# A change to a kernel

A Trainium2 kernel in raw Bass. Each change is traced through the code before it is run; then its result is given, and at the end why.

## The inputs

From the reference program:

~~~python
D_MODEL = 1024
BATCH = 1
SEQ = 256
DEPTH = 2
GRID_W = 64
CTX_LEN = 256
QBLK = 128
ROPE_THETA = 10000.0
EPS = 1e-6
POOL_GROUPS = 4
POOL_CH = 64
POOL_DIM = POOL_GROUPS * POOL_CH
POOL_WINDOWS = (2, 4, 8, 16)
HEAD_DIM = 64
GQA_HEADS = 12
GQA_KV_HEADS = 4
GQA_GROUP = GQA_HEADS // GQA_KV_HEADS
GQA_Q_DIM = GQA_HEADS * HEAD_DIM
GQA_KV_DIM = GQA_KV_HEADS * HEAD_DIM
L0_IN = POOL_DIM + GQA_Q_DIM + 2 * GQA_KV_DIM
L0_MIX = POOL_DIM + GQA_Q_DIM
MLA_HEADS = 8
MLA_NOPE = 64
MLA_ROPE = 32
MLA_QK = MLA_NOPE + MLA_ROPE
MLA_V = 64
MLA_Q_LORA = 384
MLA_KV_LORA = 256
NA_HEADS = 8
NA_HEAD_DIM = 64
NA_DIM = NA_HEADS * NA_HEAD_DIM
NA_ROWS = 8
NA_COLS = 16
L1_IN = MLA_Q_LORA + MLA_KV_LORA + MLA_ROPE + 3 * NA_DIM
L1_MIX = MLA_HEADS * MLA_V + NA_DIM
FFN_DIM = -(-8 * D_MODEL // (3 * 256)) * 256
D_MIX = D_MODEL
GLA_HEADS = 4
GLA_DK = 64
GLA_DV = 128
GLA_QK = GLA_HEADS * GLA_DK
GLA_WIDTH = GLA_HEADS * GLA_DV
GLA_LOWRANK = 16
GLA_TAU = 16.0
GLA_CHUNK = 64
def setup_inputs(seed=0):
    out = dict(first_inputs(seed))
    for name, value in second_inputs(seed + 1).items():
        if name != "x":
            out[name + "_2"] = value
    return out
def setup_inputs(seed=0):
    import zlib
    import numpy as np
    out = dict(_drawn_inputs(seed))
    spreads = {}
    factors = {'l0_norm_mix': 2.675,
     'l0_pool_scale': 2.695,
     'l0_q_gain': 8.0,
     'l0_k_gain': 8.0,
     'l1_norm_mix': 7.551,
     'l1_mla_q_a_gain': 8.0,
     'l1_mla_kv_a_gain': 6.71,
     'l1_mla_q_gain': 8.0,
     'l1_mla_k_gain': 8.0,
     'l1_na_q_gain': 8.0,
     'l1_na_k_gain': 8.0,
     'l1_na_rpb': 8.0,
     'norm1_w_2': 4.784,
     'gla_a_b_2': 4.927,
     'gla_norm_w_2': 8.0,
     'conv_b_2': 30.759,
     'ssd_norm_w_2': 31.259,
     'norm2_w_2': 3.755,
     'final_norm_w_2': 8.113,
     'd_skip_2': 8.0}
    for name, (base, spread) in spreads.items():
        noise = np.random.default_rng([zlib.crc32(name.encode()), seed]).standard_normal(out[name].shape)
        drawn = base * np.exp(spread * noise) if base else spread * noise
        out[name] = jnp.asarray(drawn.astype(out[name].dtype))
    for name, factor in factors.items():
        out[name] = (out[name] * factor).astype(out[name].dtype)
    return out
~~~

## The kernel

This version passes the check below. Parts that the changes do not touch are left out, as marked.

~~~python
import itertools
from contextlib import ExitStack
import numpy as np
import concourse.bass as bass
from concourse import mybir
F32 = mybir.dt.float32
BF16 = mybir.dt.bfloat16
F32R = mybir.dt.float32r
I32 = mybir.dt.int32
ALU = mybir.AluOpType
ACT = mybir.ActivationFunctionType
AX = mybir.AxisListType
D, T, PB = 1024, 256, 128
# ... lines 14 to 16 left out
SLOT, SLOTS = KD * WC, 4
# ... lines 18 to 51 left out
        self.sem = ctx.enter_context(nc.semaphore(name))
        self.base = 0
    def at(self, n):
        return self.base + n
# ... lines 56 to 59 left out
class Signals:
    def __init__(self, sig):
# ... lines 62 to 84 left out
        self.hi_gu = sig("hi_gate_up")
        self.hi_d = sig("hi_down")
# ... lines 87 to 94 left out
        self.ht_kept = sig("turned_kept")
        self.tok_turned, self.tok_hi, self.tok_lo = sig("tokens_turned"), sig("tokens_hi"), sig("tokens_lo")
        self.got_hi, self.got_lo = sig("gathered_hi"), sig("gathered_lo")
        self.hi_kept, self.lo_kept = sig("gathered_hi_kept"), sig("gathered_lo_kept")
        self.lo_kept_act, self.picked = sig("gathered_lo_kept_act"), sig("tokens_picked")
        self.put_turned, self.put_kept = sig("put_turned"), sig("put_kept")
        self.spread, self.spread_kept = sig("gates_spread"), sig("gates_spread_kept")
        self.ht_odd, self.scales = sig("turned_odd_kept"), sig("modulation_scales")
        self.bank_done, self.tail_added = sig("ffn_bank_done"), sig("ffn_tail_added")
# ... lines 104 to 109 stand in the diff
        self.la_product, self.la_made, self.softplus = sig("decay_product"), sig("decay_sum"), sig("decay_softplus")
        self.la_final, self.cums, self.decays = sig("decay_log"), sig("decay_cums"), sig("chunk_decays")
        self.decays_kept, self.bb_kept, self.ex_made = sig("chunk_decays_kept"), sig("cum_kept"), sig("rest_made")
        self.exps = sig("gla_exps")
        self.x8_made, self.dt_log, self.da_made = sig("dt_sum"), sig("dt_log"), sig("dt_made")
        self.conv_made, self.xb_made, self.xb_turned = sig("conv_made"), sig("conv_silu"), sig("conv_turned")
        self.xh_kept, self.cum_made, self.cum_kept = sig("x_tokens"), sig("ssd_cums"), sig("ssd_cums_kept")
        self.el_made, self.xdt_made, self.xdt2_made = sig("ssd_exps"), sig("x_dt"), sig("x_dt_rest")
        self.seg_made, self.seg_kept, self.seg_exp = sig("seg_rows"), sig("seg_kept"), sig("seg_exps")
# ... lines 119 to 138 left out
class Chain:
    def __init__(self, nc, ctx, name):
        self.sem = ctx.enter_context(nc.semaphore(name))
        self.n = 0
    def __call__(self, eng, ins):
        self.n += 1
        ins.then_inc(self.sem, 1)
# ... lines 146 to 150 left out
def build(nc, ctx, d, out):
# ... lines 152 to 157 left out
    X, XC = sb("x_sb", [PB, 2, D]), sb("ctx_sb", [PB, 2, D])
    XN = sb("normed_or_mix", [PB, 4, D])
    HT = sb("turned", [PB, KD, 512])
    P = sb("projected", [PB, 4 * L1N])
    RING = sb("weights", [PB, SLOTS, SLOT])
    AUX = sb("aux", [PB, 4096])
# ... lines 164 to 189 left out
    def sig(name):
        return Signal(nc, ctx, name)
    dve_step, act_step = Chain(nc, ctx, "dve_step"), Chain(nc, ctx, "act_step")
# ... lines 193 to 195 left out
    front_used, back_used = sig("slot_front_used"), sig("slot_back_used")
# ... lines 197 to 199 left out
    S = Signals(sig)
# ... lines 201 to 229 left out
    place = Place()
    def load_front(sp, src, n):
        s = n % SLOTS
        w = min(PART, src.shape[1])
        sp.dma_start(RING[:, s, 0:w], src[:, 0:w]).then_inc(front_in[s].sem, 16)
    def load_back(sp, src, n):
        s = n % SLOTS
        w = src.shape[1]
        if w > PART:
            sp.dma_start(RING[:, s, PART:w], src[:, PART:w]).then_inc(back_in[s].sem, 16)
        else:
            sp.sem_inc(back_in[s].sem, 16)
    def feed(sp, lo, hi):
        hi = min(hi, len(plan))
        n = lo
        while n < hi:
# ... lines 246 to 251 left out
            def front(m, src):
                if m >= SLOTS:
                    sp.wait_ge(front_used.sem, m - SLOTS + 1)
                load_front(sp, src, m)
            def back(m, src):
                if m >= SLOTS:
                    sp.wait_ge(back_used.sem, m - SLOTS + 1)
                load_back(sp, src, m)
            r = 0
            if run >= 2 * SLOTS and n >= SLOTS:
# ... lines 262 to 264 left out
                with sp.Fori(0, groups) as g:
                    for j in range(SLOTS):
                        sp.wait_ge(front_used.sem, g * SLOTS + (n + lag + j - SLOTS + 1))
                        load_front(sp, item(g * SLOTS + (i + lag + j)), n + lag + j)
                        sp.wait_ge(back_used.sem, g * SLOTS + (n + j - SLOTS + 1))
                        load_back(sp, item(g * SLOTS + (i + j)), n + j)
                r = groups * SLOTS
                for j in range(r + lag, run):
                    front(n + j, d[name][i + j])
                    back(n + j - lag, d[name][i + j - lag])
            else:
                for j in range(run):
                    front(n + j, d[name][i + j])
                    if j >= lag:
                        back(n + j - lag, d[name][i + j - lag])
            for j in range(run - lag, run):
                back(n + j, d[name][i + j])
            n += run
    def arrived(eng, n):
        eng.wait_ge(front_in[n % SLOTS].sem, 16 * (n // SLOTS + 1))
        eng.wait_ge(back_in[n % SLOTS].sem, 16 * (n // SLOTS + 1))
    def release(eng):
        eng.sem_inc(front_used.sem, 1)
        eng.sem_inc(back_used.sem, 1)
# ... lines 289 to 316 left out
    def ada_products(pe, n, between=None, ahead=()):
        a = place.n
        def rows(i):
            arrived(pe, a + i)
            if i >= 2:
                pe.wait_ge(S.ada_kept.sem, S.ada_kept.at(i - 1))
            for turn_ in range(KD // strips):
                for j in range(strips):
                    k = turn_ * strips + j
                    mm = pe.matmul(PS[32 * j:32 * (j + 1), 5 + i % 2, 0:WC], CS[:, k, :],
                                   RING[:, (a + i) % SLOTS, k * WC:(k + 1) * WC],
# ... lines 328 to 330 left out
        for i in range(n):
            if i + 1 < n:
                rows(i + 1)
            if i == 0 and between is not None:
# ... lines 335 to 344 left out
    def keep_rows(act, i):
# ... lines 346 to 349 left out
        act.activation(adar[:, i % 2, :], PS[:, 5 + i % 2, 0:WC], ACT.Copy).then_inc(S.ada_kept.sem, 1)
    def keep_cols(act, i):
        c = plan[place.n + i][1]
        act.wait_ge(S.ada_cols.sem, S.ada_cols.at(i + 1))
        act.activation(ada[:, c * per:(c + 1) * per, :],
                       PS[:, 7, 0:4 * per].rearrange("p (m c) -> p m c", c=4)[:, :, 0:3],
                       ACT.Copy).then_inc(S.ada_out.sem, 1)
# ... lines 357 to 359 left out
    def ada_bias(dve, n, at=None):
        c = plan[place.n if at is None else at][1]
# ... lines 362 to 364 left out
    def ada_done(n):
        place.n += n
# ... lines 367 to 369 left out
    def ada_row(pe, i, at=None):
        at = place.n if at is None else at
        arrived(pe, at + i)
        if i >= 4:
            pe.wait_ge(S.ada_out.sem, S.ada_out.at(i - 1))
        for turn_ in range(KD // strips):
            for j in range(strips):
                k = turn_ * strips + j
                mm = pe.matmul(ada_bank(i)[32 * j:32 * (j + 1), 0:WC], CS[:, k, :],
                               RING[:, (at + i) % SLOTS, k * WC:(k + 1) * WC],
# ... lines 380 to 387 left out
    def ada_row_kept(act, i):
# ... lines 389 to 392 left out
        act.activation(adar[:, i % 2, :], ada_bank(i)[:, 0:WC], ACT.Copy).then_inc(S.ada_kept.sem, 1)
    def ada_cols_kept(act, i, at=None):
        c = plan[(place.n if at is None else at) + i][1]
        act.wait_ge(S.ada_cols.sem, S.ada_cols.at(i + 1))
        act.activation(ada[:, c * per:(c + 1) * per, :],
                       ada_bank(i)[:, WC:WC + 4 * per].rearrange("p (m c) -> p m c", c=4)[:, :, 0:3],
                       ACT.Copy).then_inc(S.ada_out.sem, 1)
    def feed_batch(block, n):
        @block.sync
        def _(sp):
            feed(sp, place.n + SLOTS, place.n + n + SLOTS)
# ... lines 404 to 427 left out
    def keep_gate(act, g, gates):
        act.wait_ge(S.gate_made.sem, S.gate_made.at(g + 1))
        act.activation(gates[g][0], PS[:, 2 * g:2 * g + 2, :].rearrange("p a n -> p (a n)"),
                       ACT.Copy).then_inc(S.gate_kept.sem, 1)
    def modulate(streams, norm, rows=None, batch=0, gates=(), own=False, begin=(), loads=()):
# ... lines 433 to 436 left out
        with nc.Block() as block:
            @block.sync
            def _(sp):
                feed(sp, place.n + SLOTS, place.n + batch + SLOTS)
# ... lines 441 to 445 left out
            def _(act):
# ... lines 447 to 461 left out
                if rows is not None and not begin:
# ... lines 463 to 476 left out
                for b in range(0, nb, 2):
                    act.activation(XN[:, b, :], xs[b], ACT.Copy, scale=r[:, b:b + 1]).then_inc(S.ready.sem, 1)
# ... lines 479 to 495 left out
                if rows is not None and not begin:
# ... lines 497 to 564 left out
        if rows is not None and not begin:
            rows_in.done(16)
    def turn(src, tiles, nb, dst, scale=None):
        with nc.Block() as block:
# ... lines 569 to 575 left out
            def _(dve):
                for k in range(tiles):
                    dve.wait_ge(S.turned.sem, S.turned.at(k + 1))
                    if scale is None:
# ... lines 580 to 583 left out
    def linear(src, kt, n, blocks, store):
        a = place.n
# ... lines 586 to 588 left out
        with nc.Block() as block:
# ... lines 590 to 593 left out
            def _(pe):
                for q, (i, c0, w, b) in enumerate(jobs):
                    slot = (a + i) % SLOTS
                    if q == 0 or jobs[q - 1][0] != i:
                        arrived(pe, a + i)
                    if q >= 8:
                        pe.wait_ge(S.evacuated.sem, S.evacuated.at(q - 7))
                    for k in range(kt):
                        mm = pe.matmul(PS[:, q % 8, 0:w], src(k)[:, b * PB:(b + 1) * PB],
                                       RING[:, slot, k * w:(k + 1) * w], start=(k == 0), stop=(k == kt - 1))
# ... lines 604 to 613 left out
        place.n += len(ch)
    def split_linear(toks, h_hi, h_lo, room, cols, blocks, store, src=None, beside=None, gates=(), nb=0, turned=None,
                     residual=None):
        a, first, per_group = place.n, 2 * len(gates), KD // 2
# ... lines 618 to 620 left out
        if src is None:
# ... lines 622 to 629 left out
        flat = RING[:, :, :].rearrange("p s n -> p (s n)")
# ... lines 631 to 633 left out
        with nc.Block() as block:
            if beside is not None:
# ... lines 636 to 677 left out
            def _(act):
                for i in range(total):
                    for p in range(per_group):
# ... lines 681 to 683 left out
                        if p % 2 == 0:
                            arrived(act, a + 2 * i + p // 2)
                        if q >= len(pieces):
                            act.wait_ge(S.piece_used.sem, S.piece_used.at(q - len(pieces) + 1))
                        act.activation(hi_piece(i, p), raw(flat, i, p), ACT.Copy).then_inc(S.w_hi.sem, 1)
                        for k in range(2 * p, 2 * p + 2) if i == 0 else ():
                            if nb:
                                act.wait_ge(S.turned.sem, S.turned.at(k + 1))
                            act.activation(h_hi(k), src(k), ACT.Copy).then_inc(S.h_hi.sem, 1)
# ... lines 693 to 698 left out
            def _(dve):
                def lows(i):
                    for p in range(per_group):
# ... lines 702 to 705 left out
                        dve.tensor_tensor(raw(RINGR, i, p), raw(flat, i, p), hi_piece(i, p).bitcast(F32),
                                          ALU.subtract).then_inc(S.w_lo.sem, 1)
                        for k in range(2 * p, 2 * p + 2) if i == 0 else ():
                            dve.wait_ge(S.h_hi.sem, S.h_hi.at(k + 1))
                            dve.tensor_tensor(h_lo(k), src(k), h_hi(k).bitcast(F32), ALU.subtract).then_inc(S.h_lo.sem, 1)
# ... lines 711 to 732 left out
        place.n += 2 * total
# ... lines 734 to 736 left out
    def add_gated(x):
        def store(dve, ps, b, c0, w):
            t = AUX[:, 3072 + b % 2 * 512:3072 + b % 2 * 512 + w]
# ... lines 740 to 742 left out
    xnf = XN[:, :, :].rearrange("p a b -> p (a b)")
    spot = lambda i, n=1: (xnf[:, i * 512:(i + n) * 512] if i < 8 else
                           AUX[:, (i - 8) * 512:(i - 8 + n) * 512]).bitcast(BF16)
    gu = [[spot(6 * p + 2 * h, 2) for h in range(2)] for p in range(2)]
    down = [[spot(6 * p + 4 + h) for h in range(2)] for p in range(2)]
    split = [[[gu[p][h][:, w * D:(w + 1) * D] for h in range(2)] for w in range(2)] + [down[p]] for p in range(2)]
# ... lines 749 to 753 left out
    def cast_hi(act, which, j, n, free=True):
        a = place.n
        s = (a + j) % SLOTS
        act.wait_ge((back_in if which else front_in)[s].sem, (n - j) * (16 // SLOTS) + 16 * ((a + j) // SLOTS + 1))
        if which == 0:
            if free:
                act.wait_ge(S.up_done.sem, n + S.up_done.at(1))
            act.activation(gu[parity(j)][0], RING[:, s, 0:2 * D], ACT.Copy).then_inc(S.hi_gu.sem, 1)
        else:
            act.wait_ge(S.down_done.sem, n + S.down_done.at(1))
            act.activation(split[parity(j)][2][0], RING[:, s, 2 * D:3 * D], ACT.Copy).then_inc(S.hi_d.sem, 1)
    def make_lo(dve, which, j, n):
        s = (place.n + j) % SLOTS
        if which == 0:
            dve.wait_ge(S.hi_gu.sem, n + S.hi_gu.at(1))
            dve.tensor_tensor(gu[parity(j)][1], RING[:, s, 0:2 * D], gu[parity(j)][0],
                              ALU.subtract).then_inc(front_used.sem, 1)
        else:
            dve.wait_ge(S.hi_d.sem, n + S.hi_d.at(1))
            dve.tensor_tensor(split[parity(j)][2][1], RING[:, s, 2 * D:3 * D], split[parity(j)][2][0],
                              ALU.subtract).then_inc(back_used.sem, 1)
    def up_products(pe, j, n, hid, width, h_hi, h_lo, by_half=False):
        if by_half:
            pe.wait_ge(S.w_lo.sem, S.w_lo.at(1))
        else:
            pe.wait_ge(front_used.sem, n + (place.n + 1))
        pe.wait_ge(S.act_done.sem, n + S.act_done.at(1))
        for w in range(2):
            if by_half and w:
                pe.wait_ge(front_used.sem, place.n + 1)
# ... lines 784 to 790 left out
    def down_products(pe, j, n, outs, start=False, stop=False, each=None):
        pe.wait_ge(back_used.sem, n + (place.n + 1))
# ... lines 793 to 795 left out
        for b, banks in outs:
            o = slice(b * PB, (b + 1) * PB)
            for h, bank in enumerate(banks):
# ... lines 799 to 802 left out
                if each is not None and bank != outs[-1][1][-1]:
# ... lines 804 to 809 left out
    def gate_of(dve, j, n, hid, width, gate=None):
# ... lines 811 to 815 left out
        if gate is not None:
# ... lines 817 to 823 left out
        dve.tensor_tensor(hid_hl[p][1][:, 0:width], f, hid_hl[p][0][:, 0:width],
                          ALU.subtract).then_inc(S.act_done.sem, 1)
    def ffn_done(n):
        place.n += n
        for s in (S.up_done, S.down_done, S.act_done, S.prod):
            s.done(n + 2)
        for s in (S.silu_done, S.act_hi, S.hi_gu, S.hi_d):
            s.done(n)
    def ffn_parts(x, f, o, gates=None, gate=GB, first=0, ada_at=None, ada_n=0):
        a, n = place.n, f // PB * (NE if gates is not None else 1)
# ... lines 834 to 840 left out
        def products(pe):
# ... lines 842 to 851 left out
            up(0, 0, gates is None)
# ... lines 853 to 864 left out
                act.wait_ge(S.tail_added.sem, S.tail_added.at(i + 1))
                part_square(act, first + i // 2, i % 2, x[:, i // 2, i % 2 * 512:(i % 2 + 1) * 512])
        def silus(act):
            for half in halves:
                act.activation(h_hi[:, half, :], h[:, half, :], ACT.Copy).then_inc(S.h_hi.sem, 1)
            if gates is None:
                act.wait_ge(front_in[place.n % SLOTS].sem, 16 * (place.n // SLOTS + 1))
                act.activation(gu[0][0][:, 0:D], RING[:, place.n % SLOTS, 0:D], ACT.Copy).then_inc(S.w_hi.sem, 1)
                act.activation(gu[0][0][:, D:2 * D], RING[:, place.n % SLOTS, D:2 * D],
# ... lines 874 to 881 stand in the diff
                for j in range(SLOTS):
                    silu_of(act, j, g * SLOTS + j, hid, T)
                    cast_hi_loop(act, 0, j + 2, g, 0)
                    cast_hi_loop(act, 1, j + 1, g, 0)
            for c in range(rounds * SLOTS, n):
                silu_of(act, c, c, hid, T)
                if c + 2 < n:
                    cast_hi(act, 0, c + 2, c + 2)
                if c + 1 < n:
                    cast_hi(act, 1, c + 1, c + 1)
            squares(act)
        def gating(dve):
            dve.sem_inc(S.act_done.sem, 2)
            dve.sem_inc(S.prod.sem, 2)
            for i, half in enumerate(halves):
                dve.wait_ge(S.h_hi.sem, S.h_hi.at(i + 1))
                dve.tensor_tensor(h_lo[:, half, :], h[:, half, :], h_hi[:, half, :],
                                  ALU.subtract).then_inc(S.h_lo.sem, 1)
            if gates is None:
                dve.wait_ge(S.w_hi.sem, S.w_hi.at(1))
                dve.tensor_tensor(gu[0][1][:, 0:D], RING[:, place.n % SLOTS, 0:D], gu[0][0][:, 0:D],
                                  ALU.subtract).then_inc(S.w_lo.sem, 1)
                dve.wait_ge(S.hi_gu.sem, S.hi_gu.at(1))
                dve_step(dve, dve.tensor_tensor(gu[0][1][:, D:2 * D], RING[:, place.n % SLOTS, D:2 * D],
# ... lines 906 to 913 stand in the diff
                with dve.Fori(0, rounds) as g:
                    for j in range(SLOTS):
                        gate_of(dve, j, g * SLOTS + j, hid, T)
                        make_lo(dve, 0, j + 2, g * SLOTS + (j + 2))
                        make_lo(dve, 1, j + 1, g * SLOTS + (j + 1))
                for c in range(rounds * SLOTS, n):
                    gate_of(dve, c, c, hid, T)
                    if c + 2 < n:
                        make_lo(dve, 0, c + 2, c + 2)
                    if c + 1 < n:
                        make_lo(dve, 1, c + 1, c + 1)
            else:
                fc = f // PB
                def steps(e, j, c, more=2):
                    gate_of(dve, j, c, hid, T, gates[:, bass.ds(e, 1), :].rearrange("p o t -> p (o t)"))
                    if more > 1:
                        make_lo(dve, 0, j + 2, c + 2)
                    if more > 0:
                        make_lo(dve, 1, j + 1, c + 1)
# ... lines 933 to 953 left out
    def cast_hi_loop(act, which, j, g, before):
        a = place.n
# ... lines 956 to 959 left out
        if which == 0:
            act.wait_ge(S.up_done.sem, n + S.up_done.at(1))
            act.activation(gu[parity(j)][0], RING[:, s, 0:2 * D], ACT.Copy).then_inc(S.hi_gu.sem, 1)
        else:
            act.wait_ge(S.down_done.sem, n + S.down_done.at(1))
            act.activation(split[parity(j)][2][0], RING[:, s, 2 * D:3 * D], ACT.Copy).then_inc(S.hi_d.sem, 1)
    def ffn(x, f, o, gate=GB, first=0):
        a, n, beside = place.n, f // PB, 2
        place.n += beside
# ... lines 969 to 984 left out
            sg.done(beside)
        for sg in (S.h_hi, S.h_lo):
            sg.done(2)
        for sg in (S.w_hi, S.w_lo):
            sg.done(1)
        S.bank_done.done(3)
        S.tail_added.done(4)
    def moe_parts(he_hi, he_lo, put_t, fc, turn_put, keep_put):
        a, n = place.n, fc * NE
# ... lines 994 to 1000 stand in the diff
        gate_col = lambda k: ADA[:, 3, 5 * KD + k, 2:3]
        gated = lambda k: (HT[:, k // 2, k % 2 * T:(k % 2 + 1) * T], PS[:, k // 2, k % 2 * T:(k % 2 + 1) * T])
        def hid(c, w, width=CAP, at=0):
            return PS[:, 6 + c // 2 % 2, w * 2 * CAP + at:w * 2 * CAP + at + width]
        def products(pe):
            def up(e, j, c, m):
                pe.wait_ge(front_used.sem, c + (a + 1))
                pe.wait_ge(S.act_done.sem, m + S.act_done.at(1))
                hi, lo = gu4[j % SLOTS]
# ... lines 1010 to 1017 left out
            def down(j, c, m, start=False, stop=False):
                pe.wait_ge(back_used.sem, c + (a + 1))
                pe.wait_ge(S.act_done.sem, m + S.act_done.at(3))
                hi, lo = (hid_hl[j // 2 % 2][h][:, j % 2 * CAP:(j % 2 + 1) * CAP] for h in range(2))
                w_hi, w_lo = down4[j % SLOTS]
                for h, bank in enumerate((4, 5)):
                    t, o = slice(h * 512, (h + 1) * 512), PS[0:CAP, bank, :]
                    pe.matmul(o, hi, w_hi[:, t], start=start, stop=False)
                    pe.matmul(o, hi, w_lo[:, t], start=False, stop=False)
                    mm = pe.matmul(o, lo, w_hi[:, t], start=False, stop=stop)
                mm.then_inc(S.down_done.sem, 1)
# ... lines 1029 to 1034 left out
            def four(e, g, first=False, ahead=True, begins=False, ends=False):
                c, m = e * fc + g * SLOTS, e * (fc // 2) + 2 * g
                for i in range(2):
# ... lines 1038 to 1041 left out
                    for j in (2 * i, 2 * i + 1):
                        down(j, c + j, m + i, start=begins and j == 0, stop=ends and j == SLOTS - 1)
# ... lines 1044 to 1072 left out
        def silus(act):
            def gate_up(j, c, free=True):
                act.wait_ge(front_in[slot(j)].sem, (c - j) * (16 // SLOTS) + 16 * ((a + j) // SLOTS + 1))
                if free:
                    act.wait_ge(S.up_done.sem, c + S.up_done.at(-1))
                act.activation(gu4[j % SLOTS][0], RING[:, slot(j), 0:2 * D], ACT.Copy).then_inc(S.hi_gu.sem, 1)
            def down(j, c, free=True):
                act.wait_ge(back_in[slot(j)].sem, (c - j) * (16 // SLOTS) + 16 * ((a + j) // SLOTS + 1))
                if free:
                    act.wait_ge(S.down_done.sem, c + S.down_done.at(-1))
                act.activation(down4[j % SLOTS][0], RING[:, slot(j), 2 * D:3 * D], ACT.Copy).then_inc(S.hi_d.sem, 1)
            def silu_pair(i, m):
                act.wait_ge(S.up_done.sem, 2 * m + S.up_done.at(4))
                act.wait_ge(S.prod.sem, m + S.prod.at(1))
                act.activation(silu[i % 2][:, 0:2 * CAP], hid(2 * i, 0, 2 * CAP), ACT.Silu).then_inc(S.silu_done.sem, 1)
            def product_hi(i, m):
                act.wait_ge(S.prod.sem, m + S.prod.at(3))
# ... lines 1090 to 1097 stand in the diff
            keep_put(act)
            for i in range(2):
                silu_pair(i, i)
                for j in (2 * i + 2, 2 * i + 3):
                    gate_up(j + 2, j + 2)
                    if j % 2 == 0:
                        product_hi(i, i)
                    down(j, j, j >= SLOTS)
            with act.Fori(1, n // SLOTS - 1) as g:
                for i in range(2):
                    silu_pair(i, 2 * g + i)
                    for j in (2 * i + 2, 2 * i + 3):
                        gate_up(j + 2, g * SLOTS + (j + 2))
                        if j % 2 == 0:
                            product_hi(i, 2 * g + i)
                        down(j, g * SLOTS + j)
            for i in range(2):
# ... lines 1115 to 1117 left out
                for j in (2 * i + 2, 2 * i + 3):
                    if i == 0:
                        down(j, n - SLOTS + j)
            act.wait_ge(expert_out.sem, 1)
            for k in range(4, KD):
                act.activation(gated(k)[0], gated(k)[1], ACT.Copy, scale=gate_col(k)).then_inc(S.ht_odd.sem, 1)
# ... lines 1124 to 1126 left out
        def gating(dve):
            def gate_up(j, c):
                dve.wait_ge(S.hi_gu.sem, c + S.hi_gu.at(1))
                dve.tensor_tensor(gu4[j % SLOTS][1], RING[:, slot(j), 0:2 * D], gu4[j % SLOTS][0],
                                  ALU.subtract).then_inc(front_used.sem, 1)
            def down(j, c):
                dve.wait_ge(S.hi_d.sem, c + S.hi_d.at(1))
                dve.tensor_tensor(down4[j % SLOTS][1], RING[:, slot(j), 2 * D:3 * D], down4[j % SLOTS][0],
                                  ALU.subtract).then_inc(back_used.sem, 1)
            def gate_pair(i, m, between=lambda: None):
# ... lines 1137 to 1142 left out
                dve.tensor_tensor(lo, f, hi, ALU.subtract).then_inc(S.act_done.sem, 1)
            def keep_output(e):
                dve.wait_ge(S.down_done.sem, e * fc + S.down_done.at(fc + 2))
                dve.tensor_copy(oe[0:CAP, :], PS[0:CAP, 4:6, :].rearrange("p a n -> p (a n)")).then_inc(expert_kept.sem, 1)
            def four(c, m, kept=None):
                for i in range(2):
                    gate_pair(i, m + i, lambda: gate_up(2 * i + 4, c + (2 * i + 4)))
                    if i == 0 and kept is not None:
                        keep_output(kept)
                    down(2 * i + 2, c + (2 * i + 2))
                    gate_up(2 * i + 5, c + (2 * i + 5))
# ... lines 1154 to 1161 stand in the diff
            with dve.Fori(0, loops) as g:
                four(g * SLOTS, 2 * g)
            with dve.Fori(1, NE - 1) as e:
                four(e * fc, e * (fc // 2), kept=e - 1)
                with dve.Fori(1, loops) as g:
                    four(e * fc + g * SLOTS, e * (fc // 2) + 2 * g)
            e = NE - 1
            four(e * fc, e * (fc // 2), kept=e - 1)
            with dve.Fori(1, loops - 1) as g:
                four(g * SLOTS + e * fc, 2 * g + e * (fc // 2))
            for i in range(2):
                gate_pair(i, n // 2 - 2 + i)
                for j in (2 * i + 2, 2 * i + 3):
                    if i == 0:
                        down(j, n - SLOTS + j)
# ... lines 1177 to 1188 left out
    def head_norm(jobs, batch=0, pool=None, tables=None):
        at, spots = 0, []
# ... lines 1191 to 1196 left out
        with nc.Block() as block:
            if batch:
                feed_batch(block, batch)
                @block.tensor
                def _(pe):
                    if pool is not None:
# ... lines 1203 to 1205 left out
            def _(dve):
                if tables is not None:
# ... lines 1208 to 1218 left out
                for i, (v, gain, tmp, post) in enumerate(jobs):
                    dve_step(dve, dve.tensor_tensor(v, v, r[:, spots[i]].unsqueeze(2).broadcast_to(list(v.shape)),
                                                    ALU.mult))
                    if gain is not None:
                        dve_step(dve, dve.tensor_tensor(v, v, gain, ALU.mult))
                    if post is not None:
                        post(dve)
                if pool is not None:
# ... lines 1227 to 1230 left out
            def _(act):
                if pool is not None:
# ... lines 1233 to 1245 left out
        if pool is not None:
            pool[3]()
        if tables is not None:
            rows_in.done(16)
    def rope(dve, v, b, tab, tmp):
# ... lines 1251 to 1261 left out
        dve_step(dve, dve.tensor_tensor(x1, t[0], t[1], ALU.subtract))
        dve_step(dve, dve.tensor_tensor(x2, t[2], t[3], ALU.add))
    def attention(pairs, steps, scale, turns, qk_of, v_of, pt_of, out_of, bias_of=None):
# ... lines 1265 to 1284 left out
        with nc.Block() as block:
# ... lines 1286 to 1339 left out
            def _(dve):
                def top_of(t, i):
# ... lines 1342 to 1346 left out
                    if bias_of is not None:
# ... lines 1348 to 1351 left out
                    dve.tensor_scalar(nm, m, -1.0 if bias_of is not None else -scale, None,
# ... lines 1353 to 1373 left out
            def _(act):
                def keep_turn(slot):
                    for g in slots.get(slot, ()):
                        parts, to = groups[g]
                        act.wait_ge(S.kq_turned.sem, S.kq_turned.at(g + 1))
                        act.activation(to, PS[0:to.shape[0], turn_bank(g), 0:to.shape[1]],
                                       ACT.Copy).then_inc(S.kq_kept.sem, 1)
                def exp(t, i):
# ... lines 1382 to 1388 left out
                    act.activation(probs[t % 2][i][:, 0:nk], PS[:, t % 2 * 2 + i, 0:nk], ACT.Exp, bias=small(40, u),
                                   scale=1.0 if bias_of is not None else scale,
                                   accum_out=small(48, u)).then_inc(S.expd.sem, 1)
                def copy_p(t, i):
# ... lines 1393 to 1396 left out
                    act.activation(pt_of(p, s, i)[:, :, b, :],
                                   PS[:, 4 + i, 0:kb * PB].rearrange("p (j q) -> p j q", j=kb),
                                   ACT.Copy).then_inc(S.p_copied.sem, 1)
# ... lines 1400 to 1421 left out
    pool_m = AUX[:, 0:2048].rearrange("p (k g t) -> p k g t", k=2, g=4)
    pool_w = EX[0:64, 0:256]
    dT = EX[0:64, 512:2560].rearrange("p (g t) -> p g t", g=4)
    modulate([(X, 0, 0, 0), (XC, 0, 0, 1)], col("n_mix", 0, KD), rows=0, batch=6, own=True,
             begin=((X[:, :, :], "x", x_in), (XC[:, :, :], "ctx", x_in), (MKG[:, :], "mask_gla", const_in),
                    (ROPE[:, :, :, :], "rope", const_in), (AUX[:, 0:2048], "pool_m", const_in),
# ... lines 1428 to 1453 left out
    def pool_copies(act):
        for g in range(4):
            act.wait_ge(S.made.sem, S.made.at(g + 1))
            act.activation(dT[:, g, :], PS[0:64, g, :], ACT.Copy).then_inc(S.evacuated.sem, 1)
# ... lines 1458 to 1465 left out
    xnf_, auf = XN[:, :, :].rearrange("p a b -> p (a b)"), AUX[:, :]
# ... lines 1467 to 1480 left out
    def store_both(dve, ps, b, c0, w):
        g, x = (GB, X) if b < 2 else (EX, XC)
        t = AUX[:, 3072 + b % 2 * 512:3072 + b % 2 * 512 + w]
        dve_step(dve, dve.tensor_tensor(t, ps, g[:, c0:c0 + w], ALU.mult))
        return dve.tensor_tensor(x[:, b % 2, c0:c0 + w], x[:, b % 2, c0:c0 + w], t, ALU.add)
    split_linear(512, all_tokens(XNR), all_tokens(HTR), PR[:, :], groups_of("l0_w_out"), lambda c0: range(4), store_both, src=ht,
                 residual=lambda b: (X, XC)[b // 2][:, b % 2, :], gates=[(gate_row, 0, 2, 0), (ctx_gate, 0, 2, 1)])
    checkpoint(nc, "l0_mix", X)
    modulate([(X, 0, 3, 0), (XC, 0, 3, 1)], col("n_ffn", 0, KD), batch=1,
             gates=[(gate_row, 0, 5, 0), (ctx_gate, 0, 5, 1)])
    ffn(X, F0, 0)
    ffn(XC, F0, T, ctx_gate, first=2)
    checkpoint(nc, "l0", X)
    checkpoint(nc, "l0c", XC)
    p1 = P[:, :].rearrange("p (b n) -> p b n", b=4)
    modulate([(X, 1, 0, 0), (XC, 1, 0, 1)], col("n_mix", KD, KD), rows=1, batch=1, own=True,
             loads=((AUX[:, :], d["na_bias"]), (EX[:, 4608:5120], d["na_mask"])))
    def mask_bias(pool):
        pool.wait_ge(const_in.sem, 96)
        for h in range(8):
            o = AUX[:, h * 512:(h + 1) * 512]
# ... lines 1502 to 1537 left out
    bias = AUX[:, :].rearrange("p (h b k) -> p h b k", h=8, b=2)
    mixT = XC[:, :, :].rearrange("p a b -> p (a b)").rearrange("p (k t) -> p k t", k=KD)
# ... lines 1540 to 1562 left out
    U = XC[:, :, :].rearrange("p a b -> p (a b)")[:, 0:6 * 259].rearrange("p (c t) -> p c t", c=6)
# ... lines 1564 to 1566 left out
    la, bb, eb, enb, ex, qe, ke, kt = (AUX[:, i * 512:(i + 1) * 512].rearrange("p (b n) -> p b n", b=2)
# ... lines 1568 to 1580 left out
    W = hx[:, 1920:3968].rearrange("p (u h i) -> p u h i", u=4, h=4)
# ... lines 1582 to 1590 left out
    sc4 = [AUX[:, i * 512:(i + 1) * 512] for i in range(2)]
    h8 = lambda v: v.rearrange("p (h w) -> p h w", h=8)
    def scan_mixer(layer, batch):
# ... lines 1594 to 1596 left out
        with nc.Block() as block:
# ... lines 1598 to 1727 left out
            def _(dve):
# ... lines 1729 to 1734 left out
                def conv(c):
                    dve_step(dve, dve.tensor_scalar(acc[:, c, :], U[:, c, 0:T], cw(c, 0), None, ALU.mult))
                    for k in range(1, 4):
                        ins = dve.scalar_tensor_tensor(out=acc[:, c, :], in0=U[:, c, k:k + T], scalar=cw(c, k),
                                                       in1=acc[:, c, :], op0=ALU.mult, op1=ALU.add)
                        if k < 3:
                            dve_step(dve, ins)
                    ins.then_inc(M.conv_made.sem, 1)
# ... lines 1743 to 1750 left out
                dve.scalar_tensor_tensor(out=la[:, :, :], in0=la[:, :, :], scalar=0.0, in1=enb[:, :, :], op0=ALU.min,
                                         op1=ALU.subtract).then_inc(M.la_final.sem, 1)
# ... lines 1753 to 1761 left out
                dve.tensor_tensor(ex[:, :, :], PS[:, 3, :].rearrange("p (b n) -> p b n", b=2), bb[:, :, :],
                                  ALU.subtract).then_inc(M.ex_made.sem, 1)
                dve.wait_ge(M.cum_made.sem, M.cum_made.at(1))
                dve_step(dve, dve.tensor_copy(cum, PS[:, 4, 0:16].rearrange("p (b h) -> p b h", b=2)))
                dve.tensor_tensor(el, PS[:, 4, 16:32].rearrange("p (b h) -> p b h", b=2), cum,
                                  ALU.subtract).then_inc(M.cum_kept.sem, 1)
# ... lines 1768 to 1777 left out
                for u in range(4):
                    b, g = u // 2, u % 2
                    dve.wait_ge(M.seg_made.sem, M.seg_made.at(u + 1))
                    for h in range(4):
                        ins = dve.scalar_tensor_tensor(out=seg[:, u, h, :], in0=PS[:, 5 + u % 2, h * PB:(h + 1) * PB],
                                                       scalar=cum[:, b, 4 * g + h:4 * g + h + 1], in1=negm,
                                                       op0=ALU.subtract, op1=ALU.add)
                    ins.then_inc(M.seg_kept.sem, 1)
# ... lines 1786 to 1794 left out
                for h in range(4):
                    dve.wait_ge(M.st_made.sem, M.st_made.at(4 + h + 1))
                    dve_step(dve, dve.tensor_copy(st[:, h, 0, :], PS[0:64, 2 + h, 0:PB]))
                    for c in (1, 2):
                        ins = dve.scalar_tensor_tensor(
                            out=st[:, h, c, :], in0=st[:, h, c - 1, :], scalar=dec[:, 4 * h + c:4 * h + c + 1],
                            in1=PS[0:64, 2 + h, c * PB:(c + 1) * PB], op0=ALU.mult, op1=ALU.add)
                        if c == 1:
                            dve_step(dve, ins)
                    ins.then_inc(M.st_kept.sem, 1)
                dve.wait_ge(M.cb_made.sem, M.cb_made.at(1))
                for b in range(2):
                    dve.wait_ge(M.seg_exp.sem, M.seg_exp.at(2 * b + 2))
                    for g in range(2):
                        sc = PS[:, 6 - 5 * g, b * PB:(b + 1) * PB].unsqueeze(1).broadcast_to([PB, 4, PB])
                        ins = dve.tensor_tensor(W[:, 2 * b + g, :, :], seg[:, 2 * b + g, :, :], sc, ALU.mult)
                    ins.then_inc(M.w_made.sem, 1)
# ... lines 1812 to 1847 left out
            def _(act):
# ... lines 1849 to 1875 left out
                for b in range(2):
                    act.wait_ge(M.xb_turned.sem, M.xb_turned.at(b + 1))
                    act.activation(xh[:, b, :], PS[:, 5 + b, :], ACT.Copy).then_inc(M.xh_kept.sem, 1)
                act.wait_ge(M.xb_turned.sem, M.xb_turned.at(3))
                act.activation(btok, PS[:, 1, 0:PB], ACT.Copy).then_inc(M.xh_kept.sem, 1)
# ... lines 1881 to 1883 left out
                for h in range(4):
                    act.wait_ge(M.qk_turned.sem, M.qk_turned.at(h + 1))
                    act.activation(qkT[:, h, :], PS[0:64, (0, 2, 3, 4)[h], :], ACT.Copy).then_inc(M.qk_kept.sem, 1)
# ... lines 1887 to 1897 left out
                for b in range(2):
                    ins = act.activation(off, y[:, b, :], ACT.Square, accum_out=y_ss[:, b:b + 1])
                    if b == 0:
                        act_step(act, ins)
                ins.then_inc(M.y_squared.sem, 1)
# ... lines 1903 to 1908 left out
    for layer in range(2):
# ... lines 1910 to 1912 left out
        def store2(dve, ps, b, c0, w):
            if c0 < CONV:
                ins = dve.tensor_copy(tokens[:, b, c0:min(c0 + w, CONV)], ps[:, 0:min(w, CONV - c0)])
            if c0 + w > CONV:
                at = max(c0, CONV)
                ins = dve.tensor_copy(p2[:, b, at - CONV:c0 + w - CONV], ps[:, at - c0:w])
            return ins
# ... lines 1920 to 1927 left out
        def keep_conv(act):
            for j in range(3):
                act.wait_ge(S.turned.sem, S.turned.at(j + 1))
                act.activation(U[:, 2 * j:2 * j + 2, 3:259], PS[:, 4 + j, :].rearrange("p (c t) -> p c t", c=2), ACT.Copy)
# ... lines 1932 to 1945 left out
        lg, ix, h1, h2, gates, sel, pos = (SM[:, 32 + 16 * i:48 + 16 * i].rearrange("p (b e) -> p b e", b=2)
                                           for i in range(7))
# ... lines 1948 to 1951 left out
        gate_all = XC[:, :, :].rearrange("p a b -> p (a b)").rearrange("p (e t) -> p e t", e=NE)
        pick = EX[:, 0:1024].bitcast(BF16).rearrange("p (b e q) -> p b e q", b=2, e=NE)
        tok_hi, tok_lo = (XN[:, i, :].bitcast(BF16).rearrange("p (b n) -> p b n", b=2) for i in (2, 3))
        put = [EX[:, a:a + 1024].rearrange("p (e q) -> p e q", e=NE) for a in (1024, 4096)]
        putT = EX[:, 2048:4096].rearrange("p (e t) -> p e t", e=NE)
        he_hi, he_lo = (P[:, i * NE * D // 2:(i + 1) * NE * D // 2].bitcast(BF16) for i in range(2))
        HEH, HEL = (v.rearrange("p (e k q) -> p e k q", e=NE, k=KD) for v in (he_hi, he_lo))
        counts = PS[:, 3, 0:3 * NE]
        both_b = lambda v: v.rearrange("p (b e) -> p b e", b=2)
        tok_bank = lambda b: PS[:, 4 + 2 * b:6 + 2 * b, :].rearrange("p a n -> p (a n)")
        def gathered_tile(q, part):
# ... lines 1963 to 1968 stand in the diff
                for b in range(2):
                    for k in range(KD):
                        mm = pe.matmul(counts[:, b * NE:(b + 1) * NE], HT[:, k, b * PB:(b + 1) * PB],
                                       col("router", k * NE, NE), start=(k == 0), stop=(k == KD - 1))
                mm.then_inc(S.made.sem, 1)
                for b in range(2):
                    for k in range(KD):
                        t = pe.transpose(PS[:, 4 + 2 * b + k // 4, k % 4 * PB:(k % 4 + 1) * PB],
                                         HT[:, k, b * PB:(b + 1) * PB], ident)
# ... lines 1978 to 2011 left out
            def _(dve):
                def step(ins):
                    dve_step(dve, ins)
                def picks(half):
                    for e in range(4 * half, 4 * half + 4):
                        for b in range(2):
                            ins = dve.tensor_scalar(pick[:, b, e, :], iota, pos[:, b, e:e + 1], sel[:, b, e:e + 1],
                                                    ALU.is_equal, ALU.mult)
                    ins.then_inc(S.picked.sem, 1)
                def token_lo(b):
                    dve.wait_ge(S.tok_hi.sem, S.tok_hi.at(b + 1))
# ... lines 2023 to 2028 stand in the diff
                    step(dve.tensor_reduce(m, lg, AX.X, ALU.max))
                    step(dve.tensor_tensor(ix, lg, bc(m), ALU.is_lt))
                    step(dve.scalar_tensor_tensor(out=ix, in0=ix, scalar=100.0, in1=it, op0=ALU.mult, op1=ALU.add))
                    step(dve.tensor_reduce(i, ix, AX.X, ALU.min))
                    step(dve.tensor_tensor(hot, it, bc(i), ALU.is_equal))
                    if m is m1:
                        step(dve.scalar_tensor_tensor(out=lg, in0=hot, scalar=-3.0e38, in1=lg, op0=ALU.mult,
                                                      op1=ALU.add))
                dve.tensor_tensor(sel, h1, h2, ALU.add).then_inc(S.ready.sem, 1)
                dve.tensor_tensor(pd, m2, m1, ALU.subtract).then_inc(S.hop_a.sem, 1)
# ... lines 2039 to 2051 left out
                step(dve.tensor_tensor(h2, h2, bc(i1), ALU.mult))
                step(dve.tensor_tensor(gates, h1, h2, ALU.add))
                for e in range(NE):
                    q = 2 * e + 1
                    dve.wait_ge(S.got_lo.sem, S.got_lo.at(q + 1))
                    dve.tensor_copy(*gathered_tile(q, 1)).then_inc(S.lo_kept.sem, 1)
                    for b in range(2):
                        dve.tensor_scalar(put[b][:, e, :], iota, pos[:, b, e:e + 1], gates[:, b, e:e + 1],
                                          ALU.is_equal, ALU.mult)
# ... lines 2061 to 2066 stand in the diff
                act.wait_ge(S.hop_a.sem, S.hop_a.at(1))
                act.activation(pd, pd, ACT.Exp).then_inc(S.hop_b.sem, 1)
                for q in range(2 * KD + 3):
                    if q < 2 * KD:
                        act.wait_ge(S.got_hi.sem, S.got_hi.at(q + 1))
                        act.activation(*gathered_tile(q, 0), ACT.Copy).then_inc(S.hi_kept.sem, 1)
                    if q >= 3 and (q - 3) % 2 == 0:
                        act.wait_ge(S.got_lo.sem, S.got_lo.at(q - 2))
                        act.activation(*gathered_tile(q - 3, 1), ACT.Copy).then_inc(S.lo_kept_act.sem, 1)
# ... lines 2076 to 2084 left out
        def keep_put(act):
            for i in range(4):
                act.wait_ge(S.put_turned.sem, i + 1)
                act.activation(putT[:, 2 * i:2 * i + 2, :].rearrange("p e t -> p (e t)"), PS[:, i, :],
                               ACT.Copy).then_inc(S.put_kept.sem, 1)
        def spread_gates(pe):
            for e in range(NE):
                for b in range(2):
                    mm = pe.matmul(PS[:, e // 2, e % 2 * T + b * PB:e % 2 * T + (b + 1) * PB],
                                   gates[:, b, e:e + 1].broadcast_to([PB, PB]), ident, start=True, stop=True)
# ... lines 2095 to 2101 stand in the diff
                               ACT.Copy).then_inc(S.spread_kept.sem, 1)
        a, fc = place.n, F2 // PB
        n = fc * NE
        gathered = moe_parts(he_hi, he_lo, putT, fc, turn_put, keep_put)
        general = ffn_parts(X, F2, 0, gates=gate_all)
        with nc.Block() as block:
            @block.sync
            def _(sp):
                feed(sp, a + SLOTS, a + n + SLOTS)
# ... lines 2111 to 2124 left out
                act_step.n = steps
                with act.Else():
                    keep_spread(act)
                    general[1](act)
            @block.vector
            def _(dve):
                few = dve.value_load(COUNT[0:1, 0:1], min_val=0, max_val=T) <= CAP
                steps = dve_step.n
                with dve.If(few):
# ... lines 2134 to 2139 stand in the diff
        checkpoint(nc, "s1", X)
    with nc.Block() as block:
        @block.vector
        def _(dve):
            dve_step(dve, mean_square(dve, SM[:, 24:26], 2))
            dve_step(dve, rsqrt(dve, SM[:, 16:18], SM[:, 24:26], SM[:, 20:22]))
            for b in range(2):
                dve.scalar_tensor_tensor(out=XN[:, b, :], in0=X[:, b, :], scalar=SM[:, 16 + b:17 + b],
                                         in1=row(2, "fin"), op0=ALU.mult, op1=ALU.mult).then_inc(S.made.sem, 1)
# ... lines 2149 to 2198 left out
        for at, d in ((0, 32), (32, 16)):
# ... lines 2200 to 2256 left out
        at, w = ROWS[kind][name]
# ... lines 2258 to 2279 left out
~~~

## The check

Each version is built for the chip and then run in the instruction-level simulator with its race detector on. The run must end, and the outputs must be finite and agree with the reference within bounds. A version can fail by a data race, a semaphore race, a deadlock, NaN or inf, wrong values, a read of memory that it has not written, or a refusal by the build. The simulator fills memory that was never written with NaN and refuses most reads of bytes that still belong to an earlier tile.

## Change 1, to the kernel above

~~~diff
--- before.py
+++ after.py
@@ -104,6 +104,7 @@
         self.w_hi, self.w_lo = sig("weight_hi"), sig("weight_lo")
         self.h_hi, self.h_lo = sig("input_hi"), sig("input_lo")
         self.piece_used = sig("weight_piece_used")
+        self.casts_moved = sig("early_casts_moved")
 class MixSignals:
     def __init__(self, sig):
         self.al_turned, self.al_kept = sig("alpha_turned"), sig("alpha_kept")
@@ -874,8 +875,9 @@
                                ACT.Copy).then_inc(S.hi_gu.sem, 1)
             for i in range(ada_n):
                 ada_row_kept(act, i)
-            cast_hi(act, 0, 1, 1)
-            cast_hi(act, 1, 0, 0)
+            if gates is None:
+                cast_hi(act, 0, 1, 1)
+                cast_hi(act, 1, 0, 0)
             for i in range(ada_n):
                 ada_cols_kept(act, i, ada_at)
             with act.Fori(0, rounds) as g:
@@ -906,8 +908,8 @@
                                                 gu[0][0][:, D:2 * D], ALU.subtract))
                 dve.wait_ge(S.ada_kept.sem, S.ada_kept.at(ada_n))
                 dve.sem_inc(front_used.sem, 1)
-            make_lo(dve, 0, 1, 1)
-            make_lo(dve, 1, 0, 0)
+                make_lo(dve, 0, 1, 1)
+                make_lo(dve, 1, 0, 0)
             if ada_n:
                 ada_bias(dve, ada_n, ada_at)
             if gates is None:
@@ -994,7 +996,7 @@
         oe = EX[:, 0:D]
         htf = HT[:, :, :].rearrange("p a b -> p (a b)")
         gu4 = [[v[:, h * D:(h + 1) * D].bitcast(BF16) for h in range(2)]
-               for v in (xnf[:, 0:2 * D], xnf[:, 2 * D:4 * D], htf[:, 0:2 * D], htf[:, 2 * D:4 * D])]
+               for v in (xnf[:, 0:2 * D], XC[:, :, :].rearrange("p a n -> p (a n)"), htf[:, 0:2 * D], htf[:, 2 * D:4 * D])]
         down4 = [[AUX[:, (2 * i + h) * 512:(2 * i + h + 1) * 512].bitcast(BF16) for h in range(2)] for i in range(4)]
         slot = lambda j: (a + j) % SLOTS
         loops = fc // SLOTS
@@ -1090,8 +1092,6 @@
                 act.wait_ge(S.down_done.sem, 2 * m + S.down_done.at(0))
                 act.activation(hid_hl[i % 2][0][:, 0:2 * CAP], hid_f[i % 2][:, 0:2 * CAP],
                                ACT.Copy).then_inc(S.act_hi.sem, 1)
-            gate_up(1, 1, False)
-            down(0, 0, False)
             gate_up(2, 2, False)
             down(1, 1, False)
             gate_up(3, 3, False)
@@ -1154,8 +1154,6 @@
                     down(2 * i + 3, c + (2 * i + 3))
             dve.sem_inc(S.act_done.sem, 2)
             dve.sem_inc(S.prod.sem, 2)
-            gate_up(1, 1)
-            down(0, 0)
             gate_up(2, 2)
             down(1, 1)
             gate_up(3, 3)
@@ -1963,6 +1961,9 @@
             half, k = q // KD, q % KD
             return ((HEH, HEL)[part][:, 4 * half:4 * half + 4, k, :],
                     PS[:, 4 * part + q % 4, :].rearrange("p (e q) -> p e q", e=4))
+        second_gu = [XC[:, h, :].bitcast(BF16) for h in range(2)]
+        first_down = [AUX[:, h * 512:(h + 1) * 512].bitcast(BF16) for h in range(2)]
+        second, back = RING[:, (place.n + 1) % SLOTS, 0:2 * D], RING[:, place.n % SLOTS, 2 * D:3 * D]
         with nc.Block() as block:
             @block.tensor
             def _(pe):
@@ -2023,6 +2024,10 @@
                     dve.tensor_tensor(tok_lo[:, b, :], tok_bank(b), tok_hi[:, b, :],
                                       ALU.subtract).then_inc(S.tok_lo.sem, 1)
                 make_lo(dve, 0, 0, 0)
+                dve.wait_ge(S.hi_gu.sem, S.hi_gu.at(2))
+                dve.tensor_tensor(second_gu[1], second, second_gu[0], ALU.subtract).then_inc(front_used.sem, 1)
+                dve.wait_ge(S.hi_d.sem, S.hi_d.at(1))
+                dve.tensor_tensor(first_down[1], back, first_down[0], ALU.subtract).then_inc(back_used.sem, 1)
                 dve.wait_ge(S.made.sem, S.made.at(1))
                 step(dve.tensor_copy(lg, both_b(counts[:, 0:2 * NE])))
                 for m, i, hot in ((m1, i1, h1), (m2, i2, h2)):
@@ -2061,6 +2066,10 @@
             @block.scalar
             def _(act):
                 cast_hi(act, 0, 0, 0, free=False)
+                arrived(act, place.n + 1)
+                act.activation(second_gu[0], second, ACT.Copy).then_inc(S.hi_gu.sem, 1)
+                arrived(act, place.n)
+                act.activation(first_down[0], back, ACT.Copy).then_inc(S.hi_d.sem, 1)
                 for b in range(2):
                     act.wait_ge(S.tok_turned.sem, S.tok_turned.at(b + 1))
                     act.activation(tok_hi[:, b, :], tok_bank(b), ACT.Copy).then_inc(S.tok_hi.sem, 1)
@@ -2095,7 +2104,14 @@
                 if e % 2:
                     mm.then_inc(S.spread.sem, 1)
             pe.wait_ge(S.spread_kept.sem, 4)
+        def move_casts(dve):
+            for h in range(2):
+                dve_step(dve, dve.tensor_copy(down[0][h], first_down[h]))
+            for h in range(2):
+                ins = dve.tensor_copy(gu[1][h], second_gu[h])
+            ins.then_inc(S.casts_moved.sem, 1)
         def keep_spread(act):
+            act.wait_ge(S.casts_moved.sem, 1)
             for i in range(4):
                 act.wait_ge(S.spread.sem, i + 1)
                 act.activation(gate_all[:, 2 * i:2 * i + 2, :].rearrange("p e t -> p (e t)"), PS[:, i, :],
@@ -2134,6 +2150,7 @@
                     gathered[2](dve)
                 dve_step.n = steps
                 with dve.Else():
+                    move_casts(dve)
                     dve.wait_ge(S.spread_kept.sem, 4)
                     general[2](dve)
         ffn_done(n)
~~~

### Trace

1. Hunks in order.
   - `Signals` gains `casts_moved`.
   - `silus` and `gating` of `ffn_parts` run the casts of item 1 front and item 0 back only when `gates is None`.
   - `gu4[1]` moves from `xnf[2D:4D]` to XC.
   - `moe_parts` drops `gate_up(1, 1)` and `down(0, 0)` on both engines.
   - The gather block gains `second_gu` (XC), `first_down` (AUX 0:1024), two ACT casts on `S.hi_gu` and `S.hi_d`, and two DVE subtracts on `front_used` and `back_used`.
   - `move_casts` is new: four DVE copies, two through `dve_step`, the last raising `casts_moved`. `keep_spread` waits for it.
   - The Else branch on vector calls `move_casts`.

2. Addresses. `XC[:, h, :].bitcast(BF16)` is 1024 fp32 columns, or 2048 bf16. `gu4[1][h]` is the flattened XC cut at h*D, the same bytes. `first_down[h]` is AUX h*512 to (h+1)*512, exactly `down4[0][h]`. Each is 1024 bf16 wide and matches `RING[..., 2D:3D]`. The few branch therefore finds its casts where it looks for them.

3. Arrival of the early items. Does ACT wait for something not yet loaded? The branch feed starts at `a + SLOTS`, so items a to a+3 were fed earlier. `arrived(act, place.n + 1)` and `arrived(act, place.n)` wait on both halves. `place.n` is the same at the definitions and at `a = place.n`. These ACT instructions come before the token waits and depend only on DMA, so DVE's waits for `hi_gu.at(2)` and `hi_d.at(1)` are met.

4. Ring reuse. The front of item a+1 is read by ACT and then DVE before `front_used` reaches a+2; the back of item a likewise before `back_used` reaches a+1. The refill waits for `m - SLOTS + 1`, which is a+1 for item a+4. The totals match the removed calls: two `hi_gu`, one `hi_d`, two `front_used` and one `back_used` are done before the branch. This is balanced.

5. Other users of XC and AUX in the gather block. The printed lines put picks in EX, token halves in XN, gathered values in P, and `gate_all` in XC only in the Else branch. Some of the block is left out, so nothing more can be said there.

6. `move_casts` by hand. `down[0][h]` is `spot(4 + h)`, xnf 2048:3072. `gu[1][0]` is `spot(6, 2)`, xnf 3072:4096, and `gu[1][1]` is `spot(8, 2)`, AUX 0:1024. The last copy overwrites `first_down`, but both `down` copies were read and stepped first. The XN destinations held `tok_hi` and `tok_lo`, whose block has ended. All operands are SBUF bf16, legal for VectorE.

7. Can ACT overwrite XC too early in Else? `keep_spread` waits for `casts_moved` before writing `gate_all`. Only the last copy raises it; the VectorE queue is strict FIFO in the Trainium skill's PSUM page, and the first copy's output and the second's are disjoint.

8. Can PE read `gu[1]` early, since `front_used` is already at a+2? `spread_gates` ends in `pe.wait_ge(S.spread_kept.sem, 4)`. Those four increments come after ACT's wait on `casts_moved`. In addition `act_done` is raised by `gating` only after DVE's own `spread_kept` wait. That closes the Else data order.

9. Dense path. With `gates is None` the casts and `make_lo` calls run in the old order, the `make_lo` calls after the `front_used` increment. Unchanged.

10. `dve_step` is a counting chain: `self.n += 1`, then `ins.then_inc(self.sem, 1)`. The lines after that are left out, yet its uses between dependent operations (`step(dve.tensor_reduce(m, ...))` and the next reader) show that it waits for the count. The count is a Python number fixed at build; the semaphore counts what was executed. What happens across the two branches?

11. On vector, `steps = dve_step.n` is taken, the few branch is traced, `dve_step.n = steps` resets, then Else is traced. After Else comes `ffn_done(n)` and `checkpoint`, with no correction: the printed kernel has those lines contiguously. So after the block the Python count is steps plus the Else branch's steps, whichever branch ran.

12. Let K1 be the steps of the few branch and K2 those of Else before the change. If few is taken, the later waits are exact only where K1 = K2. K1 smaller would hang the final block; K1 larger would let its dependent operations go without a wait. The passing version thus implies K1 = K2 for a run on the few branch. Some lines of both `gating` bodies are left out, so the equality is inferred from that.

13. The change adds two `dve_step` calls in Else through `for h in range(2): dve_step(dve, dve.tensor_copy(down[0][h], first_down[h]))`. Nothing is added in the few branch: the removed `gate_up(1, 1)` and `down(0, 0)` incremented `front_used` and `back_used`, not the chain, and their replacements sit before the branch, also without the chain.

14. Run the few branch. Let the chain be at s before it and s + K after. Python stands at s + K + 2. The final block's `dve_step(dve, mean_square(dve, SM[:, 24:26], 2))` makes n = s + K + 3, while its instruction raises the semaphore to s + K + 1 (plus any steps inside `mean_square`, which advance both alike). The first such wait asks for two more than can arrive. VectorE issues nothing further, and no other engine raises `dve_step`.

15. Which branch runs? `few` is the value at COUNT at most CAP. `hid` packs four CAP widths in a 512-column bank, so CAP is 128 at most, against 256 tokens with two of eight experts each: 64 per expert on average. The few branch is the likely one. On Else the count is exact and steps 6 to 8 hold.

16. Weighing. The moved buffers, ring counts and Else handshake close. The unbalanced chain remains: certain on every schedule once the few branch is taken, met in the last block after the MoE. The doubt is which branch the inputs choose. The forecast is that VectorE waits for ever on `dve_step`, a hang.

Verdict before the run: it deadlocks (chance of passing: 13 in 100).

### Result

The version deadlocked.

~~~text
DeadlockException: Deadlock detected!
simulate(): machine quiescent with 17 timeline(s) still parked — deadlock:
  core 0 I-17803: parked on SemWait { wait: SyncWait { sync_type: semaphore, id: 100, ant_name: Some("dve_step"), wait_mode: sem_ge_imm, wait_value: Some(619), wait_reg: None }, receive_overhead_ns: 7 }
  core 0 I-17830: parked on SemWait { wait: SyncWait { sync_type: semaphore, id: 124, ant_name: Some("made"), wait_mode: sem_ge_imm, wait_value: Some(24), wait_reg: None }, receive_overhead_ns: 0 }
  core 0 I-17837: parked on SemWait { wait: SyncWait { sync_type: semaphore, id: 97, ant_name: Some("barrier_Pool_Activation_PE_DVE_SP_release"), wait_mode: sem_ge_imm, wait_value: Some(1), wait_reg: None }, receive_overhead_ns: 4 }
[cut]
~~~

## Trying a fix

Steps 13 and 14 found it: I-17803 waits for 619 on `dve_step`, a Python count carrying the two steps `move_casts` adds in Else only. The few branch never raises them. The copies need ordering that leaves `dve_step` alone; `casts_moved` supplies it.

~~~diff
--- before.py
+++ after.py
@@ -2107,10 +2107,11 @@
         def move_casts(dve):
             for h in range(2):
-                dve_step(dve, dve.tensor_copy(down[0][h], first_down[h]))
+                dve.tensor_copy(down[0][h], first_down[h]).then_inc(S.casts_moved.sem, 1)
+                dve.wait_ge(S.casts_moved.sem, h + 1)
             for h in range(2):
                 ins = dve.tensor_copy(gu[1][h], second_gu[h])
             ins.then_inc(S.casts_moved.sem, 1)
         def keep_spread(act):
-            act.wait_ge(S.casts_moved.sem, 1)
+            act.wait_ge(S.casts_moved.sem, 3)
             for i in range(4):
                 act.wait_ge(S.spread.sem, i + 1)
~~~

Else again adds as many chain steps as before the change, so the count after the branches suits both. `casts_moved` reaches 1 and 2 at the two `down` copies, each awaited before AUX is overwritten, and 3 at the last copy, for which ACT waits. No other printed line uses it. The remaining risk is a fault in the moved XC or AUX buffers that the deadlock hid, likely in left-out lines. Chance of passing: 87 in 100.

The patched version passed the check.

The pass confirms that the counts fit again on the branch the inputs took, likely few, since the old count hung; the patched version was not run on a chip. The patch cures the fault and keeps the early casts. The new order inside Else is likely untested. The first `gu[1]` copy still raises nothing, and ACT's wait for 3 relies on the last copy for it. One wait for 2 after both `down` copies would also protect AUX.

## Why change 1 failed

The rule comes from the code. `Chain.__call__` counts in Python with `self.n += 1` while building, and the semaphore rises when the instruction runs. After `dve_step.n = steps` and Else, later waits use the Else count whichever branch ran, so both branches have to add equally many steps. Before the change they did, to judge by the pass of that kernel; parts of both arms are left out, so their steps cannot be counted here. A chip would hang as well: no instruction ever supplies the missing increments.

The trace in hindsight. The forecast was right, for the right cause. Steps 11 to 14 decided it. Step 4 is false in "The totals match the removed calls: two `hi_gu`": the removed calls gave one `hi_gu` and one `front_used`; the others come from the standing `cast_hi(act, 0, 0, 0, free=False)` and `make_lo(dve, 0, 0, 0)`. The sums before the branch still hold. Step 7 leaned on queue order and disjoint outputs; the disjoint outputs do not bear on the question, which was whether the earlier copy's read of XC had completed. The patched version signals from three of the four copies and leaves the first `gu[1]` copy to that same reasoning; the runs likely did not reach it. Steps 10 and 12 rested on left-out lines and step 15 on an estimate; the hang supports 10 and 15, and the passes of the kernel and of the patched version support 12.

To carry over. When a step counted at build time is added inside one arm of a runtime branch whose counter is reset between arms, compare the number of steps in both arms, because later waits use the last-traced arm's count.
